# A change to a kernel

A Trainium2 kernel in Tile for eight cores. Each change is traced through the code before it is run; then its result is given, and at the end why.

## The inputs

From the reference program:

~~~python
D_MODEL = 1024
BATCH = 1
SEQ = 2048
DEPTH = 1
D_MIX = D_MODEL
D_SSM = D_MIX // 2
D_CONV = D_MIX - D_SSM
SSM_GROUP = 16
N_SSM_GROUPS = D_SSM // SSM_GROUP
SSM_STATE = 64
CONV_HEAD_DIM = 64
N_CONV_HEADS = D_CONV // CONV_HEAD_DIM
CONV_WIDTH = 3
D_IN_PROJ = D_SSM + 3 * D_CONV
D_FF = 4 * D_MODEL
RMS_EPS = 1e-6
DT_MIN = 1e-3
DT_MAX = 1e-1
kernel_name = "hymba_s5_shortconv_sandwich_block"
_first_inputs = setup_float32
_narrow_inputs = setup_float32
~~~

The reference program's inputs, by name, type and shape, before any split over the cores:

~~~text
x: bfloat16 [1, 2048, 1024]
g_pre_mix: bfloat16 [1, 1024]
w_in: bfloat16 [1, 1024, 2048]
lam_re: bfloat16 [1, 32, 64]
lam_im: bfloat16 [1, 32, 64]
log_dt: bfloat16 [1, 32]
b_re: bfloat16 [1, 32, 64, 16]
b_im: bfloat16 [1, 32, 64, 16]
c_re: bfloat16 [1, 32, 16, 64]
c_im: bfloat16 [1, 32, 16, 64]
d_skip: bfloat16 [1, 32, 16]
w_glu: bfloat16 [1, 512, 512]
conv_w: bfloat16 [1, 3, 512]
g_ssm_out: bfloat16 [1, 512]
g_conv_out: bfloat16 [1, 512]
w_out: bfloat16 [1, 1024, 1024]
g_post_mix: bfloat16 [1, 1024]
g_pre_mlp: bfloat16 [1, 1024]
w_up: bfloat16 [1, 1024, 4096]
w_down: bfloat16 [1, 4096, 1024]
g_post_mlp: bfloat16 [1, 1024]
~~~

## The kernel

This version passes the check below. Parts that the changes do not touch are left out, as marked.

~~~python
import contextlib
import math
import numpy as np
import concourse.bass as bass
import concourse.tile as tile
from concourse import mybir
from concourse.replica_groups import get_cc_xor_peer_info
ALL = ("core_a", "core_b", "hbm")
BF = mybir.dt.bfloat16
F32 = mybir.dt.float32
I32 = mybir.dt.int32
AF = mybir.ActivationFunctionType
OP = mybir.AluOpType
GROUPS = [list(range(8))]
EPS = 1e-6
MAGIC = 12582912.0
TWO_PI = 6.283184
def input_shard_spec():
    g3 = (None, ALL, None)
    g4 = (None, ALL, None, None)
    return {
        "lam_re": g3,
        "lam_im": g3,
        "log_dt": (None, ALL),
        "b_re": g4,
        "b_im": g4,
# ... lines 27 to 30 left out
def kernel(tc: tile.TileContext, ins: dict, outs: list) -> None:
    nc = tc.nc
    out = outs[0]
    PSUM = bass.MemoryType.PSUM
    ET = mybir.EngineType
    V, S, G, T, Y = nc.vector, nc.scalar, nc.gpsimd, nc.tensor, nc.sync
    with contextlib.ExitStack() as es:
        es.enter_context(tc.manual_schedule(engines={ET.PE, ET.DVE, ET.Activation, ET.Pool, ET.SP}))
        cst = es.enter_context(tc.tile_pool(name="cst", bufs=1))
        wp = es.enter_context(tc.tile_pool(name="wp", bufs=1))
        pers = es.enter_context(tc.tile_pool(name="pers", bufs=1))
        es2 = es.enter_context(contextlib.ExitStack())
        ps_mm = es.enter_context(tc.tile_pool(name="ps_mm", bufs=5, space=PSUM))
        ps_tr = es.enter_context(tc.tile_pool(name="ps_tr", bufs=2, space=PSUM))
        ps_sm = es.enter_context(tc.tile_pool(name="ps_sm", bufs=1, space=PSUM))
        act = es2.enter_context(tc.tile_pool(name="act", bufs=1))
        def mm(name="mm"):
            return ps_mm.tile([128, 512], F32, name=name, tag="mm")
        def trp(name="tr"):
            return ps_tr.tile([128, 1024], BF, name=name, tag="tr")
        def sm(name="sm", dt=BF):
            return ps_sm.tile([128, 1024 if dt == BF else 512], dt, name=name, tag="sm")
        hmt = nc.inline_tensor(np.array([[0.0, 0.0]] + [[1.0, 1.0]] * 7, dtype=np.float32).reshape(16, 1), name="hm_tab")
        ident = cst.tile([128, 128], BF, name="ident")
        HM = cst.tile([2, 1], F32, name="hm")
        X = [act.tile([128, 1024], BF, name=f"x{b}") for b in range(2)]
        TAB = act.tile([128, 2, 4, 256], BF, name="tab")
        VV = act.tile([128, 2048], F32, name="vv")
        MISC = act.tile([128, 4096], BF, name="misc")
        ACCT = act.tile([128, 2, 1024], F32, name="acct")
        ACCF = ACCT[:].rearrange("p a n -> p (a n)")
        TPH = ACCF.bitcast(I32).rearrange("p (a g c) -> p a g c", a=2, g=4)
        ACC = [ACCT[:, b] for b in range(2)]
        def oview(flat, lo, n):
            return flat[:, lo:lo + n * 64].rearrange("p (g l h) -> p g l h", g=4, l=n)
        WBS = VV[:, 0:1024].bitcast(BF).rearrange("p (q g m) -> p q g m", q=4, g=4)
        o8 = oview(MISC[:, 1024:2048].bitcast(F32), 0, 8)
        o7 = oview(MISC[:, 2048:3072].bitcast(F32), 0, 8)
        o5, o6 = oview(ACCF, 0, 9), oview(VV, 1024, 9)
        junk = MISC[:, 0:1024]
        XH = MISC[0:2, 1024:2048]
        x_in = ins["x"][0]
        w_in = ins["w_in"][0].rearrange("(k p) n -> p k n", p=128)
        cols = {"u": 0, "h": 512, "b": 1024, "c": 1536}
        WIN = {c: wp.tile([128, 8, 512], BF, name=f"wi_{c}", tag="wi", bufs=4) for c in "uhcb"}
        RAW = act.tile([12, 128], BF, name="raw")
        PVR = act.tile([36, 128], BF, name="pvr")
        BX = act.tile([128, 4, 16], BF, name="bx")
        CXr = act.tile([64, 128], BF, name="cxr")
        CYr = act.tile([64, 128], BF, name="cyr")
        lam_re, lam_im, log_dt = ins["lam_re"][0], ins["lam_im"][0], ins["log_dt"][0]
        b_re, b_im, c_re, c_im = (ins[k][0] for k in ("b_re", "b_im", "c_re", "c_im"))
        d_skip = ins["d_skip"][0]
        S.dma_start(out=WIN["u"][:, 0:4], in_=w_in[:, 0:4, 0:512])
        pid = Y.partition_id()
        Y.dma_start(out=X[0][:], in_=x_in[bass.ds(pid * 256, 128), :])
        Y.dma_start(out=X[1][:], in_=x_in[bass.ds(pid * 256 + 128, 128), :])
        Y.dma_start(out=WIN["u"][:, 4:8], in_=w_in[:, 4:8, 0:512])
        pprev = Y.snap((pid + 7) % 8)
        Y.dma_start(out=XH, in_=x_in[bass.ds(pprev * 256 + 254, 2), :])
        Y.dma_start(out=WIN["h"][:], in_=w_in[:, :, cols["h"]:cols["h"] + 512])
        Y.dma_start(out=HM[:], in_=hmt[bass.ds(pid * 2, 2), :])
        Y.dma_start(out=CXr[:, 0:64], in_=c_re.rearrange("g h p -> (g h) p"))
        Y.dma_start(out=CXr[:, 64:128], in_=c_im.rearrange("g h p -> (g h) p"))
        Y.dma_start(out=WIN["c"][:], in_=w_in[:, :, cols["c"]:cols["c"] + 512])
        Y.dma_start(out=PVR[24:36], in_=ins["conv_w"][0].rearrange("t (k p) -> (t k) p", p=128))
        Y.dma_start(out=PVR[8:12], in_=ins["g_ssm_out"][0].rearrange("(k p) -> k p", p=128))
        Y.dma_start(out=PVR[12:16], in_=ins["g_conv_out"][0].rearrange("(k p) -> k p", p=128))
        Y.dma_start(out=PVR[16:24], in_=ins["g_pre_mlp"][0].rearrange("(k p) -> k p", p=128))
        IDI = VV[:, 0:128].bitcast(I32)
        G.iota(IDI, pattern=[[1, 128]], base=0, channel_multiplier=-1)
        DSK = act.tile([4, 128], BF, name="dsk")
        G.dma_start(out=PVR[0:8], in_=ins["g_pre_mix"][0].rearrange("(k p) -> k p", p=128))
        G.dma_start(out=RAW[0:4, 0:64], in_=lam_re[:, :])
        G.dma_start(out=RAW[4:8, 0:64], in_=lam_im[:, :])
        G.dma_start(out=RAW[8:12, :], in_=log_dt.unsqueeze(1).to_broadcast([4, 128]))
        G.dma_start(out=BX[0:64], in_=b_re.rearrange("g p h -> p g h"))
        G.dma_start(out=BX[64:128], in_=b_im.rearrange("g p h -> p g h"))
        G.dma_start(out=DSK[:, :].rearrange("g (s h) -> g s h", s=8),
                    in_=d_skip.unsqueeze(1).to_broadcast([4, 8, 16]))
        US = [act.tile([128, 512], BF, name=f"us{b}", tag=f"us{b}") for b in range(2)]
        UR = [act.tile([128, 8, 64], BF, name=f"ur{b}", tag=f"ur{b}") for b in range(2)]
        coll_u = contextlib.ExitStack()
        cc = coll_u.enter_context(tc.collective(replica_groups=GROUPS, shared_outs=[UR[0][:], UR[1][:]], sems=2))
        onesc = cst.tile([128, 1], BF, name="onesc")
        onesf = cst.tile([128, 128], F32, name="onesf")
        mhalf = cst.tile([128, 2], F32, name="mhalf")
        sgn = cst.tile([128, 1], F32, name="sgn")
        nsgn = cst.tile([128, 1], F32, name="nsgn")
        wz = cst.tile([128, 512], BF, name="wz")
        V.memset(wz[:], 0.0)
        V.memset(mhalf[:], -0.5)
        scr = cst.tile([128, 2], F32, name="scr")
        S.activation(out=scr[:], in_=mhalf[:], func=AF.Exp)
        V.tensor_scalar(out=ident[:], in0=IDI, scalar1=0.0, scalar2=None, op0=OP.is_equal)
        nident = cst.tile([128, 128], BF, name="nident")
        V.tensor_scalar(out=nident[:], in0=ident[:], scalar1=-1.0, scalar2=None, op0=OP.mult)
        V.memset(onesc[:], 1.0)
        V.memset(onesf[:], 1.0)
        V.memset(sgn[0:64], -1.0)
# ... lines 131 to 133 left out
        BPAD = act.tile([128, 4, 15, 16], BF, name="bpad", tag="bpad")
        CAP = act.tile([128, 4, 16, 16], BF, name="cap")
        V.memset(BPAD[:], 0.0)
        V.memset(CAP[:], 0.0)
        JI = cst.tile([128, 17], I32, name="ji")
        G.iota(JI[:, 0:8], pattern=[[-1, 8]], base=7, channel_multiplier=0)
        G.iota(JI[:, 8:17], pattern=[[1, 9]], base=0, channel_multiplier=0)
        CI = cst.tile([128, 256], I32, name="ci")
        G.iota(CI[:], pattern=[[1, 256]], base=0, channel_multiplier=0)
        Q30 = cst.tile([128, 1], I32, name="q30")
        G.memset(Q30[:], 1 << 30)
        JF = cst.tile([128, 17], F32, name="jf")
        V.tensor_copy(JF[:], JI[:])
        def rsqrt(dst, src, scale, eps, n, tmpname):
            m = src.shape[1]
            t = pers.tile([n, m], F32, name=tmpname)
            V.tensor_scalar(out=t[:], in0=src, scalar1=scale, scalar2=eps, op0=OP.mult, op1=OP.add)
            G.tensor_tensor(out=dst, in0=t[:], in1=mhalf[0:n, 0:m], op=OP.pow)
        _n = [0]
        def f4(cols=4, dt=F32):
            _n[0] += 1
            return act.tile([128, cols], dt, name=f"f{_n[0]}")
        def tt(a, b, op=OP.mult, o=None):
            o = o if o is not None else f4()
            V.tensor_tensor(out=o[:], in0=a, in1=b, op=op)
            return o
        def ts(a, s1, op0, s2=None, op1=None, o=None):
            o = o if o is not None else f4()
            if op1 is None:
                V.tensor_scalar(out=o[:], in0=a, scalar1=s1, scalar2=None, op0=op0)
            else:
                V.tensor_scalar(out=o[:], in0=a, scalar1=s1, scalar2=s2, op0=op0, op1=op1)
            return o
        wps = mm("warm")
        for _ in range(9):
            T.matmul(wps[:], lhsT=wz[:, 0:128], rhs=wz[:], start=True, stop=True)
        PR = act.tile([128, 12], F32, name="pr")
        PV = act.tile([128, 36], F32, name="pv")
        psm = sm("psm")
        T.transpose(psm[:, 16:24], PVR[0:8], ident[0:8, 0:8])
        V.tensor_copy(PV[:, 0:8], psm[:, 16:24])
        lr, li, ldt = PR[:, 0:4], PR[:, 4:8], PR[:, 8:12]
        gpm, gsf, gpl, cwf = PV[:, 0:8], PV[:, 8:16], PV[:, 16:24], PV[:, 24:36]
        XRT = act.tile([128, 8, 256], BF, name="xrT", tag="hnT")
        HNT = act.tile([128, 8, 258], BF, name="hnT2")
        ss1 = act.tile([128, 3], F32, name="ss1")
        rs1 = act.tile([128, 3], F32, name="rs1")
        xps = []
        for b in range(2):
            pt = trp("xrt")
            for k in range(8):
                T.transpose(pt[:, k * 128:(k + 1) * 128], X[b][:, k * 128:(k + 1) * 128], ident[:])
            xps.append(pt)
            S.activation(out=junk, in_=X[b][:], func=AF.Square, accum_out=ss1[:, b:b + 1])
        def x_evac(b, q):
            V.tensor_tensor(
                out=XRT[:, q * 4:(q + 1) * 4, b * 128:(b + 1) * 128],
                in0=xps[b][:, q * 512:(q + 1) * 512].rearrange("p (k t) -> p k t", k=4),
                in1=gpm[:, q * 4:(q + 1) * 4].unsqueeze(2).to_broadcast([128, 4, 128]), op=OP.mult)
        incs = []
        def u_proj(b, mid=None):
            pu = mm("pu")
            for k in range(8):
                if mid and k == 4:
                    mid()
                T.matmul(pu[:], lhsT=XRT[:, k, b * 128:(b + 1) * 128], rhs=WIN["u"][:, k, :],
                         start=(k == 0), stop=(k == 7))
            return pu
        def u_send(b, pu):
            S.activation(out=US[b][:], in_=pu[:], func=AF.Copy, scale=rs1[:, b:b + 1])
            incs.append(cc.remote_dma_broadcast_einops(
                UR[b][:], US[b][:], remote_sem=cc.sems[b],
                rearrange="R (c s) (S ch) -> S (R c) s ch", sizes={"c": 16, "s": 8, "S": 8, "R": 8, "ch": 64}))
        x_evac(0, 0)
        V.tensor_copy(RAW[0:8, 64:128], RAW[0:8, 0:64])
        x_evac(0, 1)
        pu0 = u_proj(0, lambda: T.transpose(psm[:, 0:12], RAW[:], ident[0:12, 0:12]))
        x_evac(1, 0)
        V.tensor_copy(PR[:], psm[:, 0:12])
        dt_ = f4()
        S.activation(out=junk[0:2], in_=XH, func=AF.Square, accum_out=ss1[0:2, 2:3])
        S.activation(out=dt_[:], in_=ldt, func=AF.Exp)
        rsqrt(rs1[:, 0:2], ss1[:, 0:2], 1.0 / 1024, EPS, 128, "rt0")
        rsqrt(rs1[0:2, 2:3], ss1[0:2, 2:3], 1.0 / 1024, EPS, 2, "rth")
        x_evac(1, 1)
        al = tt(lr, dt_[:])
        th = tt(li, dt_[:])
        e1, t1, e8, t8h = f4(), f4(), f4(), f4()
        AJ = act.tile([128, 4, 17], F32, name="aj")
        MAG = act.tile([128, 4, 17], F32, name="mag")
        dg2 = VV[:, 1536:1792].rearrange("p (b t) -> p b t", b=2)
        RB = VV[:, 1792:1920].bitcast(BF)
        t0 = ts(th[:], 1.0 / (2 * math.pi), OP.mult)
        for b in range(2):
            V.tensor_scalar(out=dg2[:, b], in0=ident[:], scalar1=rs1[:, b:b + 1], scalar2=None, op0=OP.mult)
        V.tensor_tensor(out=AJ[:], in0=al[:].unsqueeze(2).to_broadcast([128, 4, 17]),
                        in1=JF[:].unsqueeze(1).to_broadcast([128, 4, 17]), op=OP.mult)
        r0 = ts(t0[:], MAGIC, OP.add, -MAGIC, OP.add)
        S.activation(out=e1[:], in_=al[:], func=AF.Exp)
        S.activation(out=t1[:], in_=al[:], func=AF.Tanh, scale=0.5)
        S.activation(out=e8[:], in_=al[:], func=AF.Exp, scale=8.0)
        S.activation(out=t8h[:], in_=al[:], func=AF.Tanh, scale=4.0)
        S.activation(out=MAG[:], in_=AJ[:], func=AF.Exp)
        fr = tt(t0[:], r0[:], OP.subtract)
# ... lines 238 to 241 left out
        l2 = tt(li, li)
        r8 = ts(t8[:], MAGIC, OP.add, -MAGIC, OP.add)
        den2 = tt(den[:], l2[:], OP.add)
        f8 = tt(t8[:], r8[:], OP.subtract)
        rden = f4()
        V.reciprocal(rden[:], den2[:])
        ts(f8[:], 4294967040.0, OP.mult, o=F8i)
        PH = act.tile([128, 2, 4, 17], I32, name="ph")
        G.tensor_tensor(out=PH[:, 0], in0=F1i[:].unsqueeze(2).to_broadcast([128, 4, 17]),
                        in1=JI[:].unsqueeze(1).to_broadcast([128, 4, 17]), op=OP.mult)
        G.tensor_tensor(out=PH[:, 1], in0=PH[:, 0], in1=Q30[:].unsqueeze(2).to_broadcast([128, 4, 17]), op=OP.add)
        G.tensor_tensor(out=TPH[:, 0], in0=F8i[:].unsqueeze(2).to_broadcast([128, 4, 256]),
                        in1=CI[:].unsqueeze(1).to_broadcast([128, 4, 256]), op=OP.mult)
        SI = TWO_PI / 4294967296.0
        TRG = act.tile([128, 2, 4, 17], F32, name="trg")
        sh = f4()
        S.activation(out=TRG[:], in_=PH[:], func=AF.Sin, scale=SI)
        S.activation(out=sh[:], in_=fr[:], func=AF.Sin, scale=TWO_PI / 2)
        V.tensor_tensor(out=rs1[0:2, 2:3], in0=rs1[0:2, 2:3], in1=HM[:], op=OP.mult)
        V.tensor_scalar(out=XH, in0=XH, scalar1=rs1[0:2, 2:3], scalar2=None, op0=OP.mult)
        def hn_scale(b):
            V.tensor_tensor(out=HNT[:, :, 2 + b * 128:2 + (b + 1) * 128], in0=XRT[:, :, b * 128:(b + 1) * 128],
                            in1=RB[:, b * 128:(b + 1) * 128].unsqueeze(1).to_broadcast([128, 8, 128]), op=OP.mult)
        prb = mm("prb")
        def bcast_rstd():
            T.matmul(prb[:, 0:256], lhsT=onesf[:], rhs=dg2.rearrange("p b t -> p (b t)"), start=True, stop=True)
# ... lines 268 to 279 left out
        V.tensor_tensor(out=HNT[:, :, 0:2], in0=pxh[:, 0:16].rearrange("p (k t) -> p k t", k=8),
                        in1=gpm.unsqueeze(2).to_broadcast([128, 8, 2]), op=OP.mult)
        em1, rho = f4(), f4()
        V.scalar_tensor_tensor(out=em1[:], in0=e1[:], scalar=1.0, in1=t1[:], op0=OP.add, op1=OP.mult)
        V.scalar_tensor_tensor(out=rho[:], in0=e8[:], scalar=1.0, in1=t8h[:], op0=OP.add, op1=OP.mult)
# ... lines 285 to 287 left out
        AR = act.tile([128, 4, 17], F32, name="ar")
        AI = act.tile([128, 4, 17], F32, name="ai")
        NRI = act.tile([128, 3, 4], F32, name="nri")
        V.tensor_tensor(out=AR[:], in0=MAG[:], in1=TRG[:, 1], op=OP.mult)
        V.tensor_tensor(out=AI[:], in0=MAG[:], in1=TRG[:, 0], op=OP.mult)
        cm1 = tt(sh[:], sh[:])
        nr = tt(em1[:], cos1)
        V.tensor_tensor(out=NRI[:, 0], in0=e1[:], in1=sin1, op=OP.mult)
        V.tensor_tensor(out=NRI[:, 2], in0=e1[:], in1=sin1, op=OP.mult)
        V.scalar_tensor_tensor(out=NRI[:, 1], in0=cm1[:], scalar=-2.0, in1=nr[:], op0=OP.mult, op1=OP.add)
        C1 = act.tile([128, 2, 4], F32, name="c1")
        C2 = act.tile([128, 2, 4], F32, name="c2")
        V.tensor_tensor(out=C1[:], in0=NRI[:, 1:3], in1=lr.unsqueeze(1).to_broadcast([128, 2, 4]), op=OP.mult)
        V.tensor_tensor(out=C2[:], in0=NRI[:, 0:2], in1=li.unsqueeze(1).to_broadcast([128, 2, 4]), op=OP.mult)
        V.tensor_tensor(out=C1[:, 0], in0=C1[:, 0], in1=C2[:, 0], op=OP.add)
        V.tensor_tensor(out=C1[:, 1], in0=C1[:, 1], in1=C2[:, 1], op=OP.subtract)
        V.tensor_tensor(out=C1[:], in0=C1[:], in1=rden[:].unsqueeze(1).to_broadcast([128, 2, 4]), op=OP.mult)
        cr, ci = C1[:, 0], C1[:, 1]
        for b in range(2):
            cc.wait_inc(cc.sems[b], incs[b], acquire=[UR[b][:]])
        coll_u.close()
        BY = act.tile([128, 4, 16], F32, name="by")
        Cx = act.tile([128, 4, 16], F32, name="cx")
        Cy = act.tile([128, 4, 16], F32, name="cy")
        S.activation(out=BY[:].rearrange("p g h -> p (g h)"), in_=pby[:, 0:64], func=AF.Copy, scale=sgn[:])
        G.tensor_tensor(out=TPH[:, 1], in0=TPH[:, 0], in1=Q30[:].unsqueeze(2).to_broadcast([128, 4, 256]), op=OP.add)
        S.activation(out=TAB[:, 0], in_=TPH[:, 0], func=AF.Sin, scale=SI)
        G.memset(WIN["b"][0:1, 0, 0:1], 0.0)
        Y.dma_start(out=WIN["b"][:], in_=w_in[:, :, cols["b"]:cols["b"] + 512])
        WO = wp.tile([128, 8, 1024], BF, name="wo", tag="wo")
        w_out = ins["w_out"][0].rearrange("(k p) n -> p k n", p=128)
        WG = wp.tile([128, 4, 512], BF, name="wg")
        gpo = cst.tile([128, 1024], BF, name="gpo")
        w_up = ins["w_up"][0].rearrange("(k p) n -> p k n", p=128)
        WU = [wp.tile([128, 8, 512], BF, name=f"wu{j}", tag="wu", bufs=8) for j in range(8)]
        Y.dma_start(out=WO[:, 4:8], in_=w_out[:, 4:8])
        Y.dma_start(out=WG[:], in_=ins["w_glu"][0].rearrange("(k p) n -> p k n", p=128))
        Y.dma_start(out=WO[:, 0:4], in_=w_out[:, 0:4])
        Y.dma_start(out=gpo[:], in_=ins["g_post_mix"][0:1, :].to_broadcast([128, 1024]))
        YC = MISC[:, 2048:3072].rearrange("p (f t) -> p f t", f=4)
        DG = {}
        zt, bt, ht = {}, {}, {}
        sqc = XRT[:, 4:8]
        def conv_h(f):
            fs = slice(f * 128, (f + 1) * 128)
            ph = mm("ph")
            for k in range(8):
                T.matmul(ph[:, 0:258], lhsT=WIN["h"][:, k, fs], rhs=HNT[:, k, :], start=(k == 0), stop=(k == 7))
            ht[f] = act.tile([128, 258], BF, name=f"hs{f}", tag="hs", bufs=3)
            S.copy(ht[f][:], ph[:, 0:258])
        def conv_c(f):
            fs = slice(f * 128, (f + 1) * 128)
            pcg = mm("pcg")
            for k in range(8):
                T.matmul(pcg[:, 0:258], lhsT=WIN["c"][:, k, fs], rhs=HNT[:, k, :], start=(k == 0), stop=(k == 7))
            return pcg
        def conv_z(f, pcg):
            zt[f] = act.tile([128, 258], BF, name=f"z{f}", tag="z", bufs=4)
            V.tensor_tensor(out=zt[f][:], in0=pcg[:, 0:258], in1=ht[f][:], op=OP.mult)
        def conv_b(f):
            fs = slice(f * 128, (f + 1) * 128)
            pb = mm("pb")
            for k in range(8):
                T.matmul(pb[:, 0:256], lhsT=WIN["b"][:, k, fs], rhs=HNT[:, k, 2:258], start=(k == 0), stop=(k == 7))
            bt[f] = act.tile([128, 256], BF, name=f"bgs{f}", tag="bgs", bufs=2)
            S.copy(bt[f][:], pb[:, 0:256])
        def conv_diag(f):
            DG[f] = act.tile([128, 3, 128], BF, name=f"dg{f}", tag="dg", bufs=2)
            for k in range(3):
                G.tensor_scalar(out=DG[f][:, k], in0=ident[:], scalar1=cwf[:, k * 4 + f:k * 4 + f + 1], scalar2=None,
                                op0=OP.mult)
        def conv_mm(f):
            pcv = mm("pcv")
            for k in range(3):
                T.matmul(pcv[:, 0:256], lhsT=DG[f][:, k], rhs=zt[f][:, k:k + 256], start=(k == 0), stop=(k == 2))
            V.tensor_tensor(out=YC[:, f], in0=pcv[:, 0:256], in1=bt[f][:], op=OP.mult)
            S.activation(out=sqc[:, f], in_=YC[:, f], func=AF.Square)
        conv_h(0)
        pth = sm("pth")
        T.transpose(pth[:, 64:128], CXr[:], ident[0:64, 0:64])
        pc0 = conv_c(0)
        def cbc(t, a, b):
            return t.unsqueeze(2).to_broadcast([128, a, b])
        def f64(nm):
            return act.tile([128, 4, 16], F32, name=nm)
        m1, m2, m3, m4 = f64("m1"), f64("m2"), f64("m3"), f64("m4")
        Bbx, Bby = f64("bbx"), f64("bby")
        V.tensor_tensor(out=m1[:], in0=BX[:], in1=cbc(cr, 4, 16), op=OP.mult)
        V.tensor_tensor(out=m2[:], in0=BY[:], in1=cbc(ci, 4, 16), op=OP.mult)
        V.tensor_tensor(out=m3[:], in0=BY[:], in1=cbc(cr, 4, 16), op=OP.mult)
        V.tensor_tensor(out=m4[:], in0=BX[:], in1=cbc(ci, 4, 16), op=OP.mult)
        V.tensor_copy(CYr[:, 0:64], CXr[:, 64:128])
        V.tensor_copy(CYr[:, 64:128], CXr[:, 0:64])
        V.tensor_tensor(out=Bbx[:], in0=m1[:], in1=m2[:], op=OP.add)
        V.tensor_tensor(out=Bby[:], in0=m3[:], in1=m4[:], op=OP.subtract)
        T.transpose(pth[:, 128:192], CYr[:], ident[0:64, 0:64])
        S.activation(out=Cx[:].rearrange("p g h -> p (g h)"), in_=pth[:, 64:128], func=AF.Copy, scale=nsgn[:])
        S.activation(out=Cy[:].rearrange("p g h -> p (g h)"), in_=pth[:, 128:192], func=AF.Copy, scale=-1.0)
        def outer(o, a, n0, n, z, eng):
            eng.tensor_tensor(out=o, in0=a[:, :, n0:n0 + n].unsqueeze(3).to_broadcast([128, 4, n, 16]),
                              in1=z[:].unsqueeze(2).to_broadcast([128, 4, n, 16]), op=OP.mult)
        WC2 = act.tile([128, 4, 8, 16], BF, name="wc2")
        def wv(q):
            return WBS[:, q].rearrange("p g (l h) -> p g l h", l=8)
        DD = act.tile([128, 4, 128], BF, name="dd")
        dcol = act.tile([128, 4], F32, name="dcol")
# ... lines 394 to 397 left out
        outer(wv(2), AI, 0, 8, Bbx, V)
        outer(o6, AI, 8, 9, Cy, G)
        G.tensor_tensor(out=CAP[:, :, 7:16, :], in0=o5, in1=o6, op=OP.add)
        outer(o7, AR, 9, 8, Cy, G)
        outer(o8, AI, 9, 8, Cx, G)
        G.tensor_tensor(out=WC2[:], in0=o7, in1=o8, op=OP.subtract)
        def late_cols():
            psc = sm("psc")
            T.transpose(psc[:, 0:4], DSK[:], ident[0:4, 0:4])
            T.transpose(psc[:, 8:44], PVR[:], ident[0:36, 0:36])
            V.tensor_copy(dcol[:], psc[:, 0:4])
            V.tensor_copy(PV[:, 8:36], psc[:, 16:44])
            for g in range(4):
                S.activation(out=DD[:, g], in_=ident[:], func=AF.Copy, scale=dcol[:, g:g + 1])
        UG = XRT[:, 0:4]
        WB = act.tile([128, 2, 4, 128], BF, name="wb", tag="wb")
        TP = act.tile([128, 4, 128], BF, name="tpz")
        PQ = VV[:, 1024:2048].bitcast(BF).rearrange("p (a g c) -> p a g c", a=2, g=4)
        YG = act.tile([128, 4, 2, 128], BF, name="yg")
        def ssm_u():
            ur2 = [MISC[:, 3072 + b * 512:3584 + b * 512].rearrange("p (g s h) -> p g s h", g=4, s=8) for b in range(2)]
            for b in range(2):
                S.copy(ur2[b], UR[b][:].rearrange("p s (g h) -> p g s h", g=4))
            S.activation(out=TAB[:, 1], in_=TPH[:, 1], func=AF.Sin, scale=SI)
            for b in range(2):
                pt = trp("ut")
                for g in range(4):
                    T.transpose(pt[:, g * 128:(g + 1) * 128], ur2[b][:, g].rearrange("p s h -> p (s h)"), ident[:])
                V.tensor_copy(
                    UG.rearrange("p g (r b c) -> p (g r) b c", r=8, b=2)[:, :, b, :],
                    pt[:, 0:512].rearrange("p (q c) -> p q c", c=16))
        def ssm_wb(q):
            pw = mm("pw")
            for g in range(4):
                T.matmul(pw[:, g * 128:(g + 1) * 128], lhsT=WBS[:, 2 * q, g], rhs=ident[:], start=True, stop=False)
                T.matmul(pw[:, g * 128:(g + 1) * 128], lhsT=WBS[:, 2 * q + 1, g], rhs=(nident if q else ident)[:],
                         start=False, stop=True)
            V.tensor_copy(WB[:, q].rearrange("p g m -> p (g m)"), pw[:])
        PB = [t.rearrange("p (a n) -> p a n", a=2) for t in (VV[:, 0:512].bitcast(BF), junk)]
        VT = VV[:, 512:1024].bitcast(BF).rearrange("p (a n) -> p a n", a=2)
        VS = act.tile([128, 512], BF, name="vs")
        def ssm_b(q):
            pb0, pb1 = mm("pb0"), mm("pb1")
            for j in range(2):
                g = q * 2 + j
                T.matmul(pb0[:, j * 256:(j + 1) * 256], lhsT=WB[:, 0, g], rhs=UG[:, g], start=True, stop=True)
            for j in range(2):
                g = q * 2 + j
                T.matmul(pb1[:, j * 256:(j + 1) * 256], lhsT=WB[:, 1, g], rhs=UG[:, g], start=True, stop=True)
            S.copy(PB[q][:, 0], pb0[:])
            S.copy(PB[q][:, 1], pb1[:])
        def ssm_scan(q):
            gs = slice(q * 2, q * 2 + 2)
            tcos = TAB[:, 1, gs].rearrange("p g c -> p (g c)")
            tsin = TAB[:, 0, gs].rearrange("p g c -> p (g c)")
            V.tensor_tensor(out=VT[:, 0], in0=PB[q][:, 0], in1=tcos, op=OP.mult)
            V.tensor_tensor(out=VT[:, 1], in0=PB[q][:, 1], in1=tsin, op=OP.mult)
            V.tensor_tensor(out=VT[:, 0], in0=VT[:, 0], in1=VT[:, 1], op=OP.add)
            for j in range(2):
                g = q * 2 + j
                V.tensor_tensor_scan(out=VS[:, j * 256:(j + 1) * 256],
                                     data0=rho[:, g:g + 1].to_broadcast([128, 256]),
                                     data1=VT[:, 0, j * 256:(j + 1) * 256], initial=0.0, op0=OP.mult, op1=OP.add)
            V.tensor_tensor(out=PQ[:, 0, gs].rearrange("p g c -> p (g c)"), in0=VS[:], in1=tcos, op=OP.mult)
            V.tensor_tensor(out=PQ[:, 1, gs].rearrange("p g c -> p (g c)"), in0=VS[:], in1=tsin, op=OP.mult)
        def ssm_y(q):
            py = mm("py")
            for j in range(2):
                g = q * 2 + j
                T.matmul(py[:, j * 256:(j + 1) * 256], lhsT=TP[:, g], rhs=UG[:, g], start=True, stop=False)
                T.matmul(py[:, j * 256 + 1:(j + 1) * 256], lhsT=CAP[:, g, 8:16, :].rearrange("p s h -> p (s h)"),
                         rhs=PQ[:, 0, g, 0:255], start=False, stop=False)
                T.matmul(py[:, j * 256 + 1:(j + 1) * 256], lhsT=WC2[:, g].rearrange("p s h -> p (s h)"),
                         rhs=PQ[:, 1, g, 0:255], start=False, stop=True)
            for j in range(2):
                S.activation(out=YG[:, q * 2 + j].rearrange("p b (r c) -> p r b c", r=8),
                             in_=py[:, j * 256:(j + 1) * 256].rearrange("p (r b c) -> p r b c", r=8, b=2),
                             func=AF.Gelu_apprx_tanh)
        def toeplitz():
            ptp = mm("ptp")
            for g in range(4):
                T.matmul(ptp[:, g * 128:(g + 1) * 128], lhsT=DD[:, g], rhs=ident[:], start=True, stop=False)
                for s in range(8):
                    T.matmul(ptp[:, g * 128 + s * 16:(g + 1) * 128],
                             lhsT=BPAD[:, g, 7 - s:15 - s, :].rearrange("p s h -> p (s h)"),
                             rhs=CAP[:, g, 7:15 - s, :].rearrange("p s h -> p (s h)"),
                             start=False, stop=(s == 7))
            S.copy(TP[:].rearrange("p g m -> p (g m)"), ptp[:])
        def wo_gain(k):
            V.tensor_scalar(out=WO[:, k], in0=WO[:, k], scalar1=gsf[:, k:k + 1], scalar2=None, op0=OP.mult)
# ... lines 488 to 497 left out
        S.activation(out=scr[:], in_=mhalf[:], func=AF.Gelu_apprx_tanh)
# ... lines 499 to 503 left out
        YR = [act.tile([128, 512], BF, name=f"yr{b}", tag=f"ur{b}") for b in range(2)]
# ... lines 505 to 511 left out
        YS = [act.tile([128, 8, 64], BF, name=f"ys{b}", tag=f"us{b}") for b in range(2)]
        incs = []
        def y_send(b):
            pt = trp("yt")
            for g in range(4):
                T.transpose(pt[:, g * 128:(g + 1) * 128], YG[:, g, b], ident[:])
            V.tensor_copy(YS[b][:].rearrange("p s (g h) -> p g s h", g=4),
                          pt[:, 0:512].rearrange("p (g s h) -> p g s h", g=4, s=8))
            incs.append(cy.remote_dma_broadcast_einops(
                YR[b][:], YS[b][:], remote_sem=cy.sems[b],
                rearrange="R (S c) s ch -> S (c s) (R ch)", sizes={"c": 16, "s": 8, "S": 8, "R": 8, "ch": 64}))
# ... lines 523 to 525 left out
        for b in range(2):
            cy.wait_inc(cy.sems[b], incs[b], acquire=[YR[b][:]])
        coll_y.close()
        G.memset(WU[0][0:1, 0, 0:1], 0.0)
# ... lines 530 to 550 left out
        def branch_ms(sq, name, scale, epow, cmul):
            p = sm("pss", F32)
            for b in range(2):
                for f in range(4):
                    T.matmul(p[:, b:b + 1], lhsT=sq[:, f, b * 128:(b + 1) * 128], rhs=onesc[:],
                             start=(f == 0), stop=(f == 3))
            t = pers.tile([128, 2], F32, name="ms" + name)
            V.tensor_scalar(out=t[:], in0=p[:, 0:2], scalar1=scale, scalar2=cmul * EPS, op0=OP.mult, op1=OP.add)
            r = pers.tile([128, 2], F32, name="r" + name)
            G.tensor_tensor(out=r[:], in0=t[:], in1=epow, op=OP.pow)
            return t, r
        YT = act.tile([128, 4, 256], BF, name="yT", tag="wb")
# ... lines 563 to 568 left out
        Y2 = act.tile([128, 4, 256], BF, name="y2", tag="bpad")
        sqs = HNT[:].rearrange("p k t -> p (k t)")[:, 0:1024].rearrange("p (f t) -> p f t", f=4)
        def glu(q):
# ... lines 572 to 577 left out
            th_ = act.tile([128, 512], BF, name="tg", tag="tg", bufs=2)
# ... lines 579 to 583 left out
        ACB = [ACCF[:, b * 512:(b + 1) * 512].bitcast(BF) for b in range(2)]
        def wo_conv(b):
            for n in range(2):
                p = mm("pwo")
                for f in range(4):
                    T.matmul(p[:], lhsT=YC[:, f, b * 128:(b + 1) * 128], rhs=WO[:, 4 + f, n * 512:(n + 1) * 512],
                             start=(f == 0), stop=(f == 3))
                S.activation(out=ACB[b][:, n * 512:(n + 1) * 512], in_=p[:], func=AF.Copy, scale=rc[:, b:b + 1])
# ... lines 592 to 597 left out
        ss2 = act.tile([128, 2, 2], F32, name="ss2")
        st2 = act.tile([128, 2], F32, name="st2")
        r2 = act.tile([128, 2], F32, name="r2")
        X1 = [pers.tile([128, 1024], BF, name=f"x1_{b}") for b in range(2)]
        XT = pers.tile([128, 8, 256], BF, name="xT")
        phalf = cst.tile([128, 2], F32, name="phalf")
        V.memset(phalf[:], 0.5)
        DQ = act.tile([128, 2, 128], BF, name="dq")
        pw2 = {}
        def wo_ssm(b, n):
            p = mm("pwo2")
            for f in range(4):
                T.matmul(p[:], lhsT=Y2[:, f, b * 128:(b + 1) * 128], rhs=WO[:, f, n * 512:(n + 1) * 512],
                         start=(f == 0), stop=False)
            pw2[b, n] = p
        def wo_add(b):
            for n in range(2):
                ns = slice(n * 512, (n + 1) * 512)
                T.matmul(pw2[b, n][:], lhsT=DQ[:, b], rhs=ACB[b][:, ns], start=False, stop=True)
                S.activation(out=junk[:, ns], in_=pw2[b, n][:], func=AF.Square, accum_out=ss2[:, b, n:n + 1])
            V.tensor_scalar(out=st2[:, b:b + 1], in0=ss2[:, b, 0:1], scalar1=ss2[:, b, 1:2], scalar2=1.0 / 1024,
                            op0=OP.add, op1=OP.mult)
            V.scalar_tensor_tensor(out=st2[:, b:b + 1], in0=ms2[:, b:b + 1], scalar=EPS, in1=st2[:, b:b + 1],
                                   op0=OP.mult, op1=OP.add)
            G.tensor_tensor(out=r2[:, b:b + 1], in0=st2[:, b:b + 1], in1=mhalf[:, 0:1], op=OP.pow)
        def resid(b):
            pt = trp("xt")
            for n in range(2):
                ns = slice(n * 512, (n + 1) * 512)
                tmp = act.tile([128, 512], BF, name="tmpx", tag="tg", bufs=2)
                V.scalar_tensor_tensor(out=tmp[:], in0=pw2[b, n][:], scalar=r2[:, b:b + 1], in1=gpo[:, ns],
                                       op0=OP.mult, op1=OP.mult)
                V.tensor_tensor(out=X1[b][:, ns], in0=tmp[:], in1=X[b][:, ns], op=OP.add)
                for k in range(n * 4, n * 4 + 4):
                    T.transpose(pt[:, k * 128:(k + 1) * 128], X1[b][:, k * 128:(k + 1) * 128], ident[:])
            for k in range(4):
                S.activation(out=XT[:, k, b * 128:(b + 1) * 128], in_=pt[:, k * 128:(k + 1) * 128], func=AF.Copy,
                             scale=gpl[:, k:k + 1])
            V.tensor_tensor(
                out=XT[:, 4:8, b * 128:(b + 1) * 128],
                in0=pt[:, 512:1024].rearrange("p (k t) -> p k t", k=4),
                in1=gpl[:, 4:8].unsqueeze(2).to_broadcast([128, 4, 128]), op=OP.mult)
        wo_ssm(0, 0)
        ms2, q2 = branch_ms(sqs, "s", 1.0 / 512, phalf[:], 4.0)
        for b in range(2):
            V.tensor_scalar(out=DQ[:, b], in0=ident[:], scalar1=q2[:, b:b + 1], scalar2=None, op0=OP.mult)
        wo_ssm(0, 1)
        wo_add(0)
# ... lines 646 to 650 left out
        H1 = wp.tile([128, 32, 256], BF, name="h1", tag="wo")
        def relu2(p, dst, shape, later=False):
            rl = pers.tile([128, 512], BF, name="rl", tag="rl", bufs=4)
            S.activation(out=rl[:], in_=p[:], func=AF.Relu)
            r_ = rl[:].rearrange("p (f t) -> p f t", f=shape)
            def sq():
                V.tensor_tensor(out=dst, in0=r_, in1=r_, op=OP.mult)
            if later:
                return sq
            sq()
        def up_half(j, b, later=False):
            p = mm("pup")
            for i in range(4):
                for k in range(8):
                    T.matmul(p[:, i * 128:(i + 1) * 128], lhsT=WU[j][:, k, i * 128:(i + 1) * 128],
                             rhs=XT[:, k, b * 128:(b + 1) * 128], start=(k == 0), stop=(k == 7))
            return relu2(p, H1[:, j * 4:(j + 1) * 4, b * 128:(b + 1) * 128], 4, later)
        def up_full(i):
            p = mm("pup")
            for j in range(2):
                f = i * 2 + j
                w = WU[f // 4]
                c0 = (f % 4) * 128
                for k in range(8):
                    T.matmul(p[:, j * 256:(j + 1) * 256], lhsT=w[:, k, c0:c0 + 128], rhs=XT[:, k],
                             start=(k == 0), stop=(k == 7))
            relu2(p, H1[:, i * 2:i * 2 + 2], 2)
        sqs_ = [up_half(j, 0, True) for j in range(3)]
        resid(1)
        for f in sqs_:
            f()
        up_half(3, 0)
        for j in range(4):
            up_half(j, 1)
        ss3 = pers.tile([128, 2], F32, name="ss3")
        r3 = pers.tile([128, 2], F32, name="r3")
        for b in range(2):
            S.activation(out=junk, in_=X1[b][:], func=AF.Square, accum_out=ss3[:, b:b + 1])
        V.tensor_scalar(out=r3[:], in0=ss3[:], scalar1=1.0 / 1024, scalar2=EPS, op0=OP.mult, op1=OP.add)
        r3sq = pers.tile([128, 2], F32, name="r3sq")
        V.reciprocal(r3sq[:], r3[:])
        r3q = pers.tile([128, 2], F32, name="r3q")
        V.tensor_tensor(out=r3q[:], in0=r3sq[:], in1=r3sq[:], op=OP.mult)
        es2.close()
        late = es.enter_context(tc.tile_pool(name="late", bufs=1, reuse_waits="tile"))
        gpp = late.tile([128, 1024], BF, name="gpp")
        w_dn = ins["w_down"][0].rearrange("(k p) n -> p k n", p=128)
        WD = []
        for j in range(8):
            if j < 4:
                t = wp.tile([128, 4, 1024], BF, name=f"wd{j}", tag="wi", bufs=4)
            else:
                t = late.tile([128, 4, 1024], BF, name=f"wd{j}")
            Y.dma_start(out=t[:], in_=w_dn[:, j * 4:(j + 1) * 4, :])
            WD.append(t)
        Y.dma_start(out=gpp[:], in_=ins["g_post_mlp"][0:1, :].to_broadcast([128, 1024]))
        eps1 = pers.tile([128, 1], F32, name="eps1")
        G.memset(eps1[:], EPS)
        for i in range(8, 15):
            up_full(i)
        S.activation(out=scr[:], in_=onesf[:, 0:2], func=AF.Sqrt)
        up_full(15)
        RV = [[wp.tile([128, 8, 512], BF, name=f"rv{b}{n}", tag="wu", bufs=8) for n in range(2)] for b in range(2)]
        outv = out[0].rearrange("(r b p) d -> b p r d", r=8, b=2)
        ssm_ = pers.tile([128, 2, 2], F32, name="ssm")
        stm = pers.tile([128, 2], F32, name="stm")
        rm = pers.tile([128, 2], F32, name="rm")
        junk2 = late.tile([128, 512], BF, name="junk2")
        for b in range(2):
            for n in range(2):
                G.memset(RV[b][n][:, 1:8], 0.0)
        cg = es.enter_context(tc.collective(
            replica_groups=GROUPS, shared_outs=[RV[b][n][:] for b in range(2) for n in range(2)], sems=8))
        for b in range(2):
            pd = []
            for n in range(2):
                ns = slice(n * 512, (n + 1) * 512)
                p = mm("pdn")
                for k in range(32):
                    T.matmul(p[:], lhsT=H1[:, k, b * 128:(b + 1) * 128], rhs=WD[k // 4][:, k % 4, ns],
                             start=(k == 0), stop=(k == 31))
                S.activation(out=junk2[:], in_=p[:], func=AF.Square, accum_out=ssm_[:, b, n:n + 1])
                pd.append(p)
            V.tensor_scalar(out=stm[:, b:b + 1], in0=ssm_[:, b, 0:1], scalar1=ssm_[:, b, 1:2], scalar2=r3q[:, b:b + 1],
                            op0=OP.add, op1=OP.mult)
            S.activation(out=rm[:, b:b + 1], in_=stm[:, b:b + 1], func=AF.Sqrt, scale=1.0 / 1024, bias=eps1[:])
            V.reciprocal(rm[:, b:b + 1], rm[:, b:b + 1])
            V.tensor_tensor(out=rm[:, b:b + 1], in0=rm[:, b:b + 1], in1=r3sq[:, b:b + 1], op=OP.mult)
            for n in range(2):
                ns = slice(n * 512, (n + 1) * 512)
                tmp = late.tile([128, 512], BF, name="tmpo", tag="tmpx", bufs=2)
                V.scalar_tensor_tensor(out=tmp[:], in0=pd[n][:], scalar=rm[:, b:b + 1], in1=gpp[:, ns],
                                       op0=OP.mult, op1=OP.mult)
                V.tensor_tensor(out=RV[b][n][:, 0], in0=tmp[:], in1=X1[b][:, ns], op=OP.add)
            for arm in tc.SwitchCoreId([ET.Pool], n=128):
                r = arm.logical % 8
                if not r and b == 0:
                    cg.wait_entry_barrier(synchronizes=[RV[q][n][:] for q in range(2) for n in range(2)])
                for n in range(2):
                    if r:
                        peer = get_cc_xor_peer_info(arm.logical, r)
                        cg.remote_dma(RV[b][n][:, r], RV[b][n][:, 0], remote_sem=cg.sems[(b * 2 + n) * 2 + r // 4],
                                      pid=peer.peer_pid, routing_id=peer.peer_routing_id,
                                      dma_engine_mask=peer.peer_dma_mask)
                    else:
                        for h, rs in enumerate(((1, 2, 3), (4, 5, 6, 7))):
                            total = sum(bin(get_cc_xor_peer_info(arm.logical + q, q).peer_dma_mask).count("1") for q in rs)
                            cg.wait_inc(cg.sems[(b * 2 + n) * 2 + h], total, acquire=[RV[b][n][:, rs[0]:rs[-1] + 1]])
            for h in range(2):
                for n in range(2):
                    Y.dma_start(out=outv[b][:, h * 4:(h + 1) * 4, n * 512:(n + 1) * 512],
                                in_=RV[b][n][:, h * 4:(h + 1) * 4])
~~~

## The check

Each version is built for the chip and then run in the instruction-level simulator with its race detector on. The run must end, and the outputs must be finite and agree with the reference within bounds. A version can fail by a data race, a semaphore race, a deadlock, NaN or inf, wrong values, a read of memory that it has not written, or a refusal by the build. The simulator fills memory that was never written with NaN and refuses most reads of bytes that still belong to an earlier tile. Tile gives a tile its slot at its first write; tiles of one tag take their slots in the order in which the code first writes them, while other ready work may be reordered; a deadlock over slots is found when the kernel is built.

## Change 1, to the kernel above

~~~diff
--- before.py
+++ after.py
@@ -74,7 +74,7 @@
         cols = {"u": 0, "h": 512, "b": 1024, "c": 1536}
         WIN = {c: wp.tile([128, 8, 512], BF, name=f"wi_{c}", tag="wi", bufs=4) for c in "uhcb"}
         RAW = act.tile([12, 128], BF, name="raw")
-        PVR = act.tile([36, 128], BF, name="pvr")
+        PVR = act.tile([44, 128], BF, name="pvr")
         BX = act.tile([128, 4, 16], BF, name="bx")
         CXr = act.tile([64, 128], BF, name="cxr")
         CYr = act.tile([64, 128], BF, name="cyr")
@@ -97,6 +97,7 @@
         Y.dma_start(out=PVR[8:12], in_=ins["g_ssm_out"][0].rearrange("(k p) -> k p", p=128))
         Y.dma_start(out=PVR[12:16], in_=ins["g_conv_out"][0].rearrange("(k p) -> k p", p=128))
         Y.dma_start(out=PVR[16:24], in_=ins["g_pre_mlp"][0].rearrange("(k p) -> k p", p=128))
+        Y.dma_start(out=PVR[36:44], in_=ins["g_post_mlp"][0].rearrange("(k p) -> k p", p=128))
         IDI = VV[:, 0:128].bitcast(I32)
         G.iota(IDI, pattern=[[1, 128]], base=0, channel_multiplier=-1)
         DSK = act.tile([4, 128], BF, name="dsk")
@@ -169,6 +170,7 @@
             T.matmul(wps[:], lhsT=wz[:, 0:128], rhs=wz[:], start=True, stop=True)
         PR = act.tile([128, 12], F32, name="pr")
         PV = act.tile([128, 36], F32, name="pv")
+        gpc = pers.tile([128, 8], F32, name="gpc")
         psm = sm("psm")
         T.transpose(psm[:, 16:24], PVR[0:8], ident[0:8, 0:8])
         V.tensor_copy(PV[:, 0:8], psm[:, 16:24])
@@ -404,9 +406,10 @@
         def late_cols():
             psc = sm("psc")
             T.transpose(psc[:, 0:4], DSK[:], ident[0:4, 0:4])
-            T.transpose(psc[:, 8:44], PVR[:], ident[0:36, 0:36])
+            T.transpose(psc[:, 8:52], PVR[:], ident[0:44, 0:44])
             V.tensor_copy(dcol[:], psc[:, 0:4])
             V.tensor_copy(PV[:, 8:36], psc[:, 16:44])
+            V.tensor_copy(gpc[:], psc[:, 44:52])
             for g in range(4):
                 S.activation(out=DD[:, g], in_=ident[:], func=AF.Copy, scale=dcol[:, g:g + 1])
         UG = XRT[:, 0:4]
@@ -687,10 +690,9 @@
         for b in range(2):
             S.activation(out=junk, in_=X1[b][:], func=AF.Square, accum_out=ss3[:, b:b + 1])
         V.tensor_scalar(out=r3[:], in0=ss3[:], scalar1=1.0 / 1024, scalar2=EPS, op0=OP.mult, op1=OP.add)
-        r3sq = pers.tile([128, 2], F32, name="r3sq")
-        V.reciprocal(r3sq[:], r3[:])
-        r3q = pers.tile([128, 2], F32, name="r3q")
-        V.tensor_tensor(out=r3q[:], in0=r3sq[:], in1=r3sq[:], op=OP.mult)
+        e3 = pers.tile([128, 2], F32, name="e3")
+        V.tensor_tensor(out=e3[:], in0=r3[:], in1=r3[:], op=OP.mult)
+        V.tensor_scalar(out=e3[:], in0=e3[:], scalar1=EPS, scalar2=None, op0=OP.mult)
         es2.close()
         late = es.enter_context(tc.tile_pool(name="late", bufs=1, reuse_waits="tile"))
         gpp = late.tile([128, 1024], BF, name="gpp")
@@ -704,59 +706,96 @@
             Y.dma_start(out=t[:], in_=w_dn[:, j * 4:(j + 1) * 4, :])
             WD.append(t)
         Y.dma_start(out=gpp[:], in_=ins["g_post_mlp"][0:1, :].to_broadcast([128, 1024]))
-        eps1 = pers.tile([128, 1], F32, name="eps1")
-        G.memset(eps1[:], EPS)
-        for i in range(8, 15):
+        identf = late.tile([128, 128], F32, name="identf")
+        V.tensor_copy(identf[:], ident[:])
+        X1L = [late.tile([128, 512], BF, name=f"x1l{c}") for c in range(2)]
+        e3l = pers.tile([128, 2], F32, name="e3l")
+        for c in range(2):
+            Y.dma_start(out=X1L[c][:], in_=X1[1][c * 64:(c + 1) * 64, :].rearrange("t (n d) -> t n d", n=2))
+        up_full(8)
+        up_full(9)
+        pe3 = sm("pe3", F32)
+        for c in range(2):
+            T.matmul(pe3[:, c:c + 1], lhsT=identf[:, c * 64:(c + 1) * 64].unsqueeze(2).to_broadcast([128, 64, 2]),
+                     rhs=e3[:, 1:2], start=True, stop=True)
+        V.tensor_copy(e3l[:], pe3[:, 0:2])
+        for i in range(10, 15):
             up_full(i)
         S.activation(out=scr[:], in_=onesf[:, 0:2], func=AF.Sqrt)
         up_full(15)
-        RV = [[wp.tile([128, 8, 512], BF, name=f"rv{b}{n}", tag="wu", bufs=8) for n in range(2)] for b in range(2)]
+        RV = [wp.tile([128, 8, 512], BF, name=f"rv{q}", tag="wu", bufs=8) for q in range(4)]
         outv = out[0].rearrange("(r b p) d -> b p r d", r=8, b=2)
-        ssm_ = pers.tile([128, 2, 2], F32, name="ssm")
-        stm = pers.tile([128, 2], F32, name="stm")
-        rm = pers.tile([128, 2], F32, name="rm")
+        outh = out[0].rearrange("(r q t) (n d) -> q (t n) r d", r=8, q=4, n=2)
+        ssm_ = pers.tile([128, 2], F32, name="ssm")
+        rm = pers.tile([128, 3], F32, name="rm")
         junk2 = late.tile([128, 512], BF, name="junk2")
-        for b in range(2):
-            for n in range(2):
-                G.memset(RV[b][n][:, 1:8], 0.0)
+        for q in range(4):
+            G.memset(RV[q][:, 1:8], 0.0)
         cg = es.enter_context(tc.collective(
-            replica_groups=GROUPS, shared_outs=[RV[b][n][:] for b in range(2) for n in range(2)], sems=8))
-        for b in range(2):
-            pd = []
-            for n in range(2):
-                ns = slice(n * 512, (n + 1) * 512)
-                p = mm("pdn")
-                for k in range(32):
-                    T.matmul(p[:], lhsT=H1[:, k, b * 128:(b + 1) * 128], rhs=WD[k // 4][:, k % 4, ns],
-                             start=(k == 0), stop=(k == 31))
-                S.activation(out=junk2[:], in_=p[:], func=AF.Square, accum_out=ssm_[:, b, n:n + 1])
-                pd.append(p)
-            V.tensor_scalar(out=stm[:, b:b + 1], in0=ssm_[:, b, 0:1], scalar1=ssm_[:, b, 1:2], scalar2=r3q[:, b:b + 1],
-                            op0=OP.add, op1=OP.mult)
-            S.activation(out=rm[:, b:b + 1], in_=stm[:, b:b + 1], func=AF.Sqrt, scale=1.0 / 1024, bias=eps1[:])
-            V.reciprocal(rm[:, b:b + 1], rm[:, b:b + 1])
-            V.tensor_tensor(out=rm[:, b:b + 1], in0=rm[:, b:b + 1], in1=r3sq[:, b:b + 1], op=OP.mult)
-            for n in range(2):
-                ns = slice(n * 512, (n + 1) * 512)
-                tmp = late.tile([128, 512], BF, name="tmpo", tag="tmpx", bufs=2)
-                V.scalar_tensor_tensor(out=tmp[:], in0=pd[n][:], scalar=rm[:, b:b + 1], in1=gpp[:, ns],
-                                       op0=OP.mult, op1=OP.mult)
-                V.tensor_tensor(out=RV[b][n][:, 0], in0=tmp[:], in1=X1[b][:, ns], op=OP.add)
+            replica_groups=GROUPS, shared_outs=[RV[q][:] for q in range(4)], sems=8))
+        def gather(qs):
             for arm in tc.SwitchCoreId([ET.Pool], n=128):
                 r = arm.logical % 8
-                if not r and b == 0:
-                    cg.wait_entry_barrier(synchronizes=[RV[q][n][:] for q in range(2) for n in range(2)])
-                for n in range(2):
+                if not r and qs[0] == 0:
+                    cg.wait_entry_barrier(synchronizes=[RV[q][:] for q in range(4)])
+                for q in qs:
                     if r:
                         peer = get_cc_xor_peer_info(arm.logical, r)
-                        cg.remote_dma(RV[b][n][:, r], RV[b][n][:, 0], remote_sem=cg.sems[(b * 2 + n) * 2 + r // 4],
+                        cg.remote_dma(RV[q][:, r], RV[q][:, 0], remote_sem=cg.sems[q * 2 + r // 4],
                                       pid=peer.peer_pid, routing_id=peer.peer_routing_id,
                                       dma_engine_mask=peer.peer_dma_mask)
                     else:
                         for h, rs in enumerate(((1, 2, 3), (4, 5, 6, 7))):
-                            total = sum(bin(get_cc_xor_peer_info(arm.logical + q, q).peer_dma_mask).count("1") for q in rs)
-                            cg.wait_inc(cg.sems[(b * 2 + n) * 2 + h], total, acquire=[RV[b][n][:, rs[0]:rs[-1] + 1]])
+                            total = sum(bin(get_cc_xor_peer_info(arm.logical + p, p).peer_dma_mask).count("1") for p in rs)
+                            cg.wait_inc(cg.sems[q * 2 + h], total, acquire=[RV[q][:, rs[0]:rs[-1] + 1]])
+        pd = []
+        for n in range(2):
+            ns = slice(n * 512, (n + 1) * 512)
+            p = mm("pdn")
+            for k in range(32):
+                T.matmul(p[:], lhsT=H1[:, k, 0:128], rhs=WD[k // 4][:, k % 4, ns], start=(k == 0), stop=(k == 31))
+            S.activation(out=junk2[:], in_=p[:], func=AF.Square, accum_out=ssm_[:, n:n + 1])
+            pd.append(p)
+        V.tensor_tensor(out=ssm_[:, 0:1], in0=ssm_[:, 0:1], in1=ssm_[:, 1:2], op=OP.add)
+        S.activation(out=rm[:, 0:1], in_=ssm_[:, 0:1], func=AF.Sqrt, scale=1.0 / 1024, bias=e3[:, 0:1])
+        V.reciprocal(rm[:, 0:1], rm[:, 0:1])
+        for n in range(2):
+            ns = slice(n * 512, (n + 1) * 512)
+            tmp = late.tile([128, 512], BF, name="tmpo", tag="tmpx", bufs=2)
+            V.scalar_tensor_tensor(out=tmp[:], in0=pd[n][:], scalar=rm[:, 0:1], in1=gpp[:, ns],
+                                   op0=OP.mult, op1=OP.mult)
+            V.tensor_tensor(out=RV[n][:, 0], in0=tmp[:], in1=X1[0][:, ns], op=OP.add)
+        gather((0, 1))
+        for h in range(2):
+            for n in range(2):
+                Y.dma_start(out=outv[0][:, h * 4:(h + 1) * 4, n * 512:(n + 1) * 512], in_=RV[n][:, h * 4:(h + 1) * 4])
+        for c in range(2):
+            MT = late.tile([128, 4, 64, 2], BF, name=f"mt{c}")
+            SQ = late.tile([128, 2, 4, 64], BF, name=f"sq{c}")
+            ts_ = slice(128 + c * 64, 192 + c * 64)
+            pss = ps_sm.tile([128, 512], F32, name="psr", tag="sm")
+            for n in range(2):
+                p = mm("pdt")
+                for i in range(4):
+                    f = n * 4 + i
+                    for k in range(32):
+                        T.matmul(p[:, i * 64:(i + 1) * 64], lhsT=WD[k // 4][:, k % 4, f * 128:(f + 1) * 128],
+                                 rhs=H1[:, k, ts_], start=(k == 0), stop=(k == 31))
+                p4 = p[:, 0:256].rearrange("p (i t) -> p i t", i=4)
+                S.activation(out=SQ[:, n], in_=p4, func=AF.Square)
+                V.tensor_tensor(out=MT[:, :, :, n], in0=p4,
+                                in1=gpc[:, n * 4:n * 4 + 4].unsqueeze(2).to_broadcast([128, 4, 64]), op=OP.mult)
+            for n in range(2):
+                for i in range(4):
+                    T.matmul(pss[:, 0:1], lhsT=SQ[:, n, i].unsqueeze(2).to_broadcast([128, 64, 2]), rhs=onesc[:],
+                             start=(n + i == 0), stop=(n + i == 4))
+            pt = trp("mt")
+            for i in range(4):
+                T.transpose(pt[:, i * 128:(i + 1) * 128], MT[:, i].rearrange("p t n -> p (t n)"), ident[:])
+            S.activation(out=rm[:, 1 + c:2 + c], in_=pss[:, 0:1], func=AF.Sqrt, scale=1.0 / 1024, bias=e3l[:, c:c + 1])
+            V.reciprocal(rm[:, 1 + c:2 + c], rm[:, 1 + c:2 + c])
+            V.scalar_tensor_tensor(out=RV[2 + c][:, 0], in0=pt[:, 0:512], scalar=rm[:, 1 + c:2 + c], in1=X1L[c][:],
+                                   op0=OP.mult, op1=OP.add)
+            gather((2 + c,))
             for h in range(2):
-                for n in range(2):
-                    Y.dma_start(out=outv[b][:, h * 4:(h + 1) * 4, n * 512:(n + 1) * 512],
-                                in_=RV[b][n][:, h * 4:(h + 1) * 4])
+                Y.dma_start(out=outh[2 + c][:, h * 4:(h + 1) * 4], in_=RV[2 + c][:, h * 4:(h + 1) * 4])
~~~

### Trace

1. Hunks in order.
   - PVR grows from 36 to 44 partitions.
   - One Y DMA fills `PVR[36:44]` with g_post_mlp.
   - `gpc` [128,8] F32 joins pers.
   - `late_cols` transposes 44 rows into `psc[:, 8:52]` and copies columns 44:52 to gpc.
   - `r3sq`/`r3q` become `e3` (EPS·r3²).
   - `eps1` goes. `identf`, `X1L`, `e3l` and tile `pe3` (tag sm) arrive.
   - RV becomes a flat list of four tiles under tag wu; `outh` is added.
   - The gather becomes a function over q with semaphores `q * 2 + r // 4`.
   - Block b=0 keeps its form. Block b=1 becomes two 64-token chunks, computed transposed, with MT, SQ, tag sm (`psr`), tag tr, and RV[2], RV[3].

2. PVR and gpc. Does column 44 hold g_post_mlp? `T.transpose(psc[:, 8:52], PVR[:], ident[0:44, 0:44])` puts row j in column 8+j. Row 36 lands in 44 and row 43 in 51, so `psc[:, 44:52]` gives gpc[p,k] = g[k·128+p]. The copy to `PV[:, 8:36]` still reads 16:44, which are rows 8 to 35. Row writers are 0:8 (G), 8:12, 12:16, 16:24, 24:36 and the new 36:44, so all 44 rows have one. The Trainium skill (PSUM) says 2-byte transposes write pairs as aligned words. The start is byte 16 and the count 44 is even, so each element lands at its own address. The tile bytes per partition are unchanged.

3. Algebra of e3. The old factor was (1/r3)/sqrt(ssq/(1024·r3²)+EPS), which equals 1/sqrt(ssq/1024 + EPS·r3²). The new lines square r3, multiply by EPS and pass the result as `bias=e3[:, 0:1]`, an F32 [128,1] SBUF pointer, legal for an activation. The values agree. Readers of the removed r3sq, r3q, eps1 and stm were all in the replaced block. One line sums `ssm_[:, 0:1]` with `ssm_[:, 1:2]` in place; both come from the two accum_out writes for n=0 and n=1. Closed.

4. Space. Is late larger than the region act frees? Late holds gpp 2K, wd4..7 32K, junk2 1K, tmpx 2K, identf 0.5K, X1L 2K, MT 2K and SQ 2K: about 43.5K. Act's X, TAB, VV, MISC and ACCT alone are 4+4+8+8+8 = 32K; XRT and HNT add 8K, US and UR 4K, BPAD and CAP about 4K, which passes 43.5K before hs, z, tg and yg. Pers gains gpc, e3 and e3l and loses r3sq, r3q, eps1 and stm, so the peak does not rise.

5. X1L DMA. The out is `X1L[c][:]`, [128,512]; the in is `X1[1][c * 64:(c + 1) * 64, :]` seen as [64,2,512]. Are unequal shapes refused? Both sides have 65,536 elements, and row-major order maps (t,n,d) to partition 2t+n. The skill's DMA page takes the engine count from the largest divisor, up to 16, of both sides' slowest dims; 64 and 128 give k=16. The source partition is dim 0 with step one row, and the later dims stay inside the row of 1024, so the page's warning about stepping partitions in later dims does not apply. Whether the builder compares shapes is not shown. It remains a risk. X1[1] is written by V in `resid(1)` ahead of this, and the DMA is a tracked reader.

6. pe3. `identf[:, c * 64:(c + 1) * 64].unsqueeze(2).to_broadcast([128, 64, 2])` is a stationary operand with 128 columns, column 2t+n selecting token c·64+t. Against `rhs=e3[:, 1:2]` the output row 2t+n is e3 of token 128+c·64+t. Both operands are F32, as in `bcast_rstd`. A step of 0 in a later dim is a plain element step, which fits the operand form the SBUF page describes. Groups c=0 and c=1 each start and stop before the next, so the second start's clearing of bits spoils nothing. identf is written by V beforehand, and both columns of e3l are copied afterwards.

7. Tags. sm has one slot: pe3 is read by V's copy, then psr c=0 is first written by its 8 matmuls and read by the Sqrt, then psr c=1. Does any reader wait on a later writer? The Sqrt for c=0 needs only c=0 matmuls, which T issues before any of c=1. The mm tag has five slots: pdn0, pdn1, four pdt. The sixth needs an early slot, freed once its earlier readers finish; V's `scalar_tensor_tensor` on pd[n] needs rm, which comes from S's Sqrt and V's reciprocal. RV takes four slots of wu in order, from WU[0..3], last read in `up_half`, while `up_full(8..15)` reads WU[4..7]. No cycle.

8. Transposed product, c=0, n=0, i=0: `lhsT=WD[k // 4][:, k % 4, 0:128]`, `rhs=H1[:, k, 128:192]`, 32 trips into `p[:, 0:64]`. Partition is feature, column is token. Last, c=1, n=1, i=3: f=7, features 896:1024, tokens 192:256, columns 192:256. The four groups in one bank run one after another. Columns 256:512 are never written, and p4 reads 0:256 only.

9. Sum of squares. Flags: start at n+i==0 only, at (0,0). Stop at n+i==4: n=0 reaches 3, n=1 reaches 4 at i=3, so only the last trip. All eight slices accumulate, each with SQ broadcast to 128 columns, so pss row 2t+n is the total over 1024 features. SQ is complete for both n before this loop. S and V both read p; Tile keeps two engines in one bank apart.

10. Layout of MT. `MT[:, :, :, n]` takes [128,4,64] with step 2. `MT[:, i]` flattened as (t n) transposes into `pt[:, i * 128:(i + 1) * 128]`, row 2t+n, column i·128+d, that is feature n·512+i·128+d. X1L row 2t+n, column j is feature n·512+j of the same token. gpc column n·4+i matches f. The final operation has one PSUM tensor input, pt in bf16, and SBUF X1L, which is legal, as reads of any dtype are allowed.

11. Output rows. `outh` q=2+c gives row r·256+(2+c)·64+t, which is r·256+128+c·64+t, the old b=1 rows. Merging (t n): strides 1024 and 512 with n=2 make one stride of 512. Shapes are [128,4,512] on both sides.

12. Gather. Semaphores for q=0..3 are 0..7, each used once; r//4 sends 1..3 to h=0 and 4..7 to h=1, matching the waited sets. In the sum the loop variable is p, so q is not captured. The explicit `wait_entry_barrier` stands only in the arms with r = 0, at qs[0]==0, for all four RV. Slots 1:8 are memset before the collective opens, slot 0 is written by V before each gather. Pool on core 0 blocks in gather((0, 1)), but no other engine needs later Pool work to feed chunks 2 and 3. No deadlock, and no shared increment.

13. Weighing. Indices, flags, semaphores and space close. The riskiest new accesses are the X1L DMA with unequal shapes and the broadcast stationary operands; the map to 2t+n is fixed by `"t (n d) -> t n d"` and matched by `outh`'s `(t n)`. A builder refusal of either is the only fault left possible, and no printed line supports it. The forecast is a pass.

Verdict before the run: it passes the check (chance of passing: 75 in 100).

### Result

The version was refused by the build.

~~~text
AssertionError: matmul: the stationary operand (lhsT) lowers to [[128, 128], [1, 64], [0, 2]], which must be a [K, M] pattern with exactly one free dimension (got 3 dims including the partition dim); slice or rearrange lhsT so its free dims merge (the compiler back end: "RHS AP can only have one free dimension")
~~~

## Why change 1 failed

Another version passed the same check. Against the failing version:

~~~diff
--- before.py
+++ after.py
@@ -706,8 +706,8 @@
             Y.dma_start(out=t[:], in_=w_dn[:, j * 4:(j + 1) * 4, :])
             WD.append(t)
         Y.dma_start(out=gpp[:], in_=ins["g_post_mlp"][0:1, :].to_broadcast([128, 1024]))
-        identf = late.tile([128, 128], F32, name="identf")
-        V.tensor_copy(identf[:], ident[:])
+        identd = late.tile([128, 128, 2], F32, name="identd")
+        V.tensor_copy(identd[:], ident[:].unsqueeze(2).to_broadcast([128, 128, 2]))
         X1L = [late.tile([128, 512], BF, name=f"x1l{c}") for c in range(2)]
         e3l = pers.tile([128, 2], F32, name="e3l")
         for c in range(2):
@@ -716,7 +716,7 @@
         up_full(9)
         pe3 = sm("pe3", F32)
         for c in range(2):
-            T.matmul(pe3[:, c:c + 1], lhsT=identf[:, c * 64:(c + 1) * 64].unsqueeze(2).to_broadcast([128, 64, 2]),
+            T.matmul(pe3[:, c:c + 1], lhsT=identd[:, c * 64:(c + 1) * 64].rearrange("p t n -> p (t n)"),
                      rhs=e3[:, 1:2], start=True, stop=True)
         V.tensor_copy(e3l[:], pe3[:, 0:2])
         for i in range(10, 15):
@@ -771,24 +771,27 @@
                 Y.dma_start(out=outv[0][:, h * 4:(h + 1) * 4, n * 512:(n + 1) * 512], in_=RV[n][:, h * 4:(h + 1) * 4])
         for c in range(2):
             MT = late.tile([128, 4, 64, 2], BF, name=f"mt{c}")
-            SQ = late.tile([128, 2, 4, 64], BF, name=f"sq{c}")
+            SQ = late.tile([128, 2, 4, 64, 2], BF, name=f"sq{c}")
             ts_ = slice(128 + c * 64, 192 + c * 64)
             pss = ps_sm.tile([128, 512], F32, name="psr", tag="sm")
+            def sums(n):
+                for i in range(4):
+                    T.matmul(pss[:, 0:1], lhsT=SQ[:, n, i].rearrange("p t n -> p (t n)"), rhs=onesc[:],
+                             start=(n + i == 0), stop=(n + i == 4))
             for n in range(2):
                 p = mm("pdt")
                 for i in range(4):
+                    if n and i == 1:
+                        sums(0)
                     f = n * 4 + i
                     for k in range(32):
                         T.matmul(p[:, i * 64:(i + 1) * 64], lhsT=WD[k // 4][:, k % 4, f * 128:(f + 1) * 128],
                                  rhs=H1[:, k, ts_], start=(k == 0), stop=(k == 31))
                 p4 = p[:, 0:256].rearrange("p (i t) -> p i t", i=4)
-                S.activation(out=SQ[:, n], in_=p4, func=AF.Square)
+                S.activation(out=SQ[:, n], in_=p4.unsqueeze(3).to_broadcast([128, 4, 64, 2]), func=AF.Square)
                 V.tensor_tensor(out=MT[:, :, :, n], in0=p4,
                                 in1=gpc[:, n * 4:n * 4 + 4].unsqueeze(2).to_broadcast([128, 4, 64]), op=OP.mult)
-            for n in range(2):
-                for i in range(4):
-                    T.matmul(pss[:, 0:1], lhsT=SQ[:, n, i].unsqueeze(2).to_broadcast([128, 64, 2]), rhs=onesc[:],
-                             start=(n + i == 0), stop=(n + i == 4))
+            sums(1)
             pt = trp("mt")
             for i in range(4):
                 T.transpose(pt[:, i * 128:(i + 1) * 128], MT[:, i].rearrange("p t n -> p (t n)"), ident[:])
~~~

The message prints `[[128, 128], [1, 64], [0, 2]]`. The partition step of 128 elements is the row of `identf`, a [128,128] tile. The matmul is therefore the `pe3` one, with `identf[:, c * 64:(c + 1) * 64].unsqueeze(2).to_broadcast([128, 64, 2])` as `lhsT`.

That view has two free dims, 64 of step 1 and 2 of step 0. They cannot merge: a merge would need the outer step to be 2 × 0 = 0, and it is 1. The deciding rule comes from the message: the stationary operand must be a [K, M] pattern with exactly one free dimension. The Trainium skill's SBUF page describes a general operand with several step/count pairs and does not state this narrower rule.

`SQ[:, n, i].unsqueeze(2).to_broadcast([128, 64, 2])` has the same shape of fault with a row of 512. It comes later in the code and was never reached (not run).

The repair cures both. `identd` and the wider `SQ` hold each column twice in memory, the doubling having moved to the inputs of `V.tensor_copy` and `S.activation`. `rearrange("p t n -> p (t n)")` then merges into one run of 128. Moving `sums(0)` into the loop has no part in the cure.

On a chip. The build refuses this version, so no program exists and nothing reaches a chip.

The trace in hindsight. Step 6 went wrong: "A step of 0 in a later dim is a plain element step, which fits the operand form the SBUF page describes." It took the general operand form as permission for the stationary operand and never wrote out the lowered dims. Step 9 accepted the same broadcast on `SQ`. Step 13 named broadcast stationary operands as a risk, then closed it on the absence of a printed rule.

Step 6's comparison with `bcast_rstd` is true of the F32 dtype, but it says nothing of a broadcast `lhsT`, since `lhsT=onesf[:]` there has one free dim. The printed kernel gave a hint: stationary operands such as `CAP[:, g, 8:16, :]`, `WC2[:, g]` and the `BPAD` slice are all flattened with `rearrange("p s h -> p (s h)")`. A step-0 dim behind a step of 1 cannot be flattened that way.

Step 12 is also false if Pool "blocks" in the gather for the arrival counts: `cg.wait_inc` by default only declares a count and holds no engine. The other risk named, the `X1L` DMA with unequal shapes, stands unchanged in the passing version.

To carry over. When a change passes a broadcast or multi-dim view as `lhsT`, write out its lowered [step, count] pairs and check that the free dims merge into one; an inner step of 0 behind a step of 1 does not merge.
